# A change to a kernel

A Trainium2 kernel in raw Bass. Each change is traced through the code before it is run; then its result is given, and at the end why.

## The inputs

From the reference program:

~~~python
D_MODEL = 1024
BATCH = 1
SEQ = 256
DEPTH = 2
CHUNK = 64
Q_BLOCK = 128
N_MIXERS = 3
EPS = 1e-6
RET_HEADS = 4
RET_DK = D_MODEL
RET_DV = 2 * D_MODEL
RET_HK = RET_DK // RET_HEADS
RET_HV = RET_DV // RET_HEADS
RET_IN = 2 * RET_DK + 2 * RET_DV
ROPE_BASE = 10000.0
FOX_HEADS = 16
FOX_HD = 64
FOX_W = FOX_HEADS * FOX_HD
FOX_IN = 4 * FOX_W + FOX_HEADS
FOX_FORGET_BIAS = 2.0
GLA_HEADS = 4
GLA_DK = D_MODEL // 2
GLA_DV = D_MODEL
GLA_HK = GLA_DK // GLA_HEADS
GLA_HV = GLA_DV // GLA_HEADS
GLA_RANK = 16
GLA_TAU = 16.0
GLA_IN = 2 * GLA_DK + 2 * GLA_DV + GLA_RANK
MAX_POS_OFFSET = 100000
DEEPNORM_ALPHA = (2.0 * DEPTH) ** 0.25
DEEPNORM_BETA = (8.0 * DEPTH) ** -0.25
LN_EPS = 1e-5
NEG_INF = -1e30
CONV_KERNEL = 31
SHORT_KERNEL = 3
NSA_HEADS = 16
NSA_KV_HEADS = 4
NSA_GROUP = NSA_HEADS // NSA_KV_HEADS
HEAD_DIM = D_MODEL // NSA_HEADS
CMP_BLOCK = 32
CMP_STRIDE = 16
SLC_BLOCK = 64
SLC_TOP_N = 16
SLC_FORCED_LOCAL = 2
FORCE_BONUS = 1e4
WINDOW = 512
NSA_QBLK = 64
def setup_inputs(seed=0):
    out = dict(first_inputs(seed))
    for name, value in second_inputs(seed + 1).items():
        if name != "x":
            out[name + "_2"] = value
    return out
def setup_inputs(seed=0):
    import zlib
    import numpy as np
    out = dict(_drawn_inputs(seed))
    spreads = {}
    factors = {'norm_g': 3.479,
     'fox_b_f': 3.172,
     'fox_q_gain': 8.0,
     'fox_k_gain': 8.0,
     'final_g': 48.484,
     'conf_b_dw_2': 36.952,
     'conf_ln_g_2': 93.876,
     'conf_ln_b_2': 109.505}
    for name, (base, spread) in spreads.items():
        noise = np.random.default_rng([zlib.crc32(name.encode()), seed]).standard_normal(out[name].shape)
        drawn = base * np.exp(spread * noise) if base else spread * noise
        out[name] = __import__('jax').numpy.asarray(drawn.astype(out[name].dtype))
    for name, factor in factors.items():
        out[name] = (out[name] * factor).astype(out[name].dtype)
    return out
~~~

## The kernel

This version passes the check below. Parts that the changes do not touch are left out, as marked.

~~~python
from contextlib import ExitStack
import numpy as np
import concourse.bass as bass
from concourse import mybir
F32 = mybir.dt.float32
I32 = mybir.dt.int32
ACT = mybir.ActivationFunctionType
ALU = mybir.AluOpType
AX = mybir.AxisListType
P = 128
D = 1024
KB = D // P
T = 256
NT = T // P
# ... lines 15 to 48 left out
V_MB, V_NORM, V_CB, V_CG, V_CBETA, V_SC = 0, 4, 6, 7, 8, 9
# ... lines 50 to 53 left out
C_IDENT, C_INV = 0, 128
# ... lines 55 to 70 left out
    half = RHK // 2
# ... lines 72 to 85 left out
    for at, name in ((V_NORM, "norm_g"), (V_CB, "conf_b_dw_2"), (V_CG, "conf_ln_g_2"), (V_CBETA, "conf_ln_b_2")):
# ... lines 87 to 94 left out
    half = np.tile(0.5 * np.eye(QUAD, dtype=np.float32), (STACK, 1))
# ... lines 96 to 110 left out
CHUNK_AT = {key: n for n, key in enumerate(PLAN)}
PRE = len(PLAN)
SHIFT, SCALE, GATE = range(3)
MOD_ROWS = KB // 2
# ... lines 115 to 131 left out
MOD_AT = {what: at for at, (kind, what) in enumerate(LOADS) if kind == "mod"}
# ... lines 133 to 183 left out
OUT_BANKS = {"ret_out": "ret_y", "fox_out": "fox_y", "conf_out": "conf_y", "ffn_down": "ffn_y", "sc_out": "sc_y"}
TOKEN_MAJOR = ("ret_v", "ret_g", "fox_q", "fox_k", "fox_v")
BANKS = bank_plan()
BANK_AT = {(name, i): n for n, (name, i, _) in enumerate(BANKS)}
NBANK = 8
# ... lines 189 to 212 left out
def build(nc, t, out):
# ... lines 214 to 217 left out
    with ctx:
        def sb(name, shape, dt=F32):
            return ctx.enter_context(nc.sbuf_tensor(name, shape, dt))
        def sem(name):
            return ctx.enter_context(nc.semaphore(name))
# ... lines 223 to 227 left out
        xr = sb("xr", [P, 2, KB, T], F32R)
# ... lines 229 to 238 left out
        in_scale = sb("in_scale", [P, KB])
        in_shift = sb("in_shift", [P, KB])
# ... lines 241 to 266 left out
        psum = ctx.enter_context(nc.psum_tensor("psum", [P, NBANK, 512], F32))
        def region(at, *shape):
            n = int(np.prod(shape))
            v = R[:, at:at + n]
# ... lines 271 to 275 left out
        ident = const[:, C_IDENT:C_IDENT + P]
# ... lines 277 to 279 left out
        def split_region(at, *shape):
            n = int(np.prod(shape))
            return [H[:, at + i * n:at + (i + 1) * n].rearrange("p (a b) -> p a b", a=shape[0]) for i in range(2)]
# ... lines 283 to 288 left out
        affine_t = region(6400, 4, T)
# ... lines 290 to 303 left out
        xn1 = region(8192, NT, D)
# ... lines 305 to 335 left out
        e_x = [[xr[:, i].rearrange("p k t -> p (k t)")[:, q * D:(q + 1) * D].rearrange("p (k t) -> p k t", k=KB)
# ... lines 337 to 356 left out
        weights_used = sem("weights_used")
# ... lines 358 to 366 left out
        bf_loaded = sem("bf_loaded")
        pos_loaded = sem("pos_loaded")
        rows_loaded = sem("rows_loaded")
        final_loaded = sem("final_loaded")
        decay_loaded = sem("decay_loaded")
        bank_filled = sem("bank_filled")
# ... lines 373 to 378 stand in the diff
        ffn_low = sem("ffn_low")
        sc_low = sem("sc_low")
        over_done = sem("over_done")
        emptied = {"A": sem("bank_emptied_by_scalar"), "D": sem("bank_emptied_by_vector")}
        mod_columns = sem("mod_columns")
        sumsq_ready = sem("sumsq_ready")
        root_asked = sem("root_asked")
        root_ready = sem("root_ready")
        xn_ready = sem("xn_ready")
# ... lines 388 to 436 left out
        def cols(w, at, n=COLS):
            return w.rearrange("(k p) n -> p k n", p=P)[:, :, at:at + n]
        def rows(w, at, n=ROWS):
            return w.rearrange("(r p) n -> p r n", p=P)[:, at:at + n, :]
        w_ret, w_fox = t["ret_w_in"][0], t["fox_w_in"][0]
        w_conf, w_sc = t["conf_w_in_2"][0], t["sc_w_in_2"][0]
        COL_SOURCES = {
            "ret_q": (w_ret, 0), "ret_k": (w_ret, D), "ret_v": (w_ret, 2 * D), "ret_g": (w_ret, 2 * D + RV),
            "fox_q": (w_fox, 0), "fox_k": (w_fox, D), "fox_v": (w_fox, 2 * D), "fox_g": (w_fox, 3 * D),
# ... lines 446 to 451 left out
        def as_cols(flat, n):
            return flat.rearrange("p (k n) -> p k n", k=n)
# ... lines 454 to 461 left out
        def ring_slot(at):
            s = at % RING
# ... lines 464 to 467 left out
        def pre_load(n):
            name, i = PLAN[n]
            slot = ring_slot(loaded_at(n))
            if name in COL_SOURCES:
                w, at = COL_SOURCES[name]
                width = chunk_width(n)
                return as_cols(slot, KB)[:, :, 0:width], cols(w, at + COLS * i, width)
            blocks = chunk_blocks(n)
            return as_rows(slot, ROWS)[:, 0:blocks, :], rows(ROW_SOURCES[name], ROWS * i, blocks)
# ... lines 477 to 484 left out
        def released(u):
            if unit_counted(u):
                return weights_used, sum(unit_counted(v) for v in range(u + 1))
            return bank_filled, unit_bank(u) + 1
        def used_units(n):
# ... lines 490 to 492 left out
            if name in COL_SOURCES:
                w = chunk_width(n)
                narrow = None if w == COLS else (lambda a: as_cols(a, 4)[:, :, 0:w])
                return [(0, narrow), (1, narrow)]
            blocks = chunk_blocks(n)
            return [(h, None) for h in range(2)] if blocks > 2 else [(0, None)]
# ... lines 499 to 501 left out
        def expert_unit_released(e, j, half):
            if j < 2 * PAIRS:
                if half == 0:
                    return weights_used, e * EXPERT_UNITS_COUNTED + PRE_UNITS_COUNTED + j + 1
# ... lines 506 to 520 left out
        def sweeps(eng, body, before=None, again=None, after=None):
# ... lines 522 to 538 left out
        def _(sp):
            def load(at):
# ... lines 541 to 556 left out
                sp.dma_start(dst, src).then_inc(slot_filled[at % RING], 16)
            def stack(g):
                sp.wait_ge(emptied["D"], emptied_by(BANK_AT["conf_a", g])[1])
                blocks = slice(2 * g, 2 * g + 2)
                sp.dma_start(u_rows[blocks].rearrange("k p x -> p k x"), u_pad[:, blocks, :]).then_inc(rows_out[g], 16)
# ... lines 562 to 613 left out
        def _(pe):
            mm = nc.tensor.matmul
            def take_bank(name, i):
                n = BANK_AT[name, i]
                if n >= NBANK:
                    who, count = emptied_by(n - NBANK)
                    pe.wait_ge(emptied[who], count)
                return psum[:, n % NBANK, :]
            def wait_emptied(name, i):
                who, count = emptied_by(BANK_AT[name, i])
                pe.wait_ge(emptied[who], count)
            def unit(n, half, view):
                pe.wait_ge(unit_ready, 2 * n + half + 1)
                return [view(units[:, (2 * n + half) % UNITS, i, :]) for i in range(2)]
            def product(dst, left, right, first, last):
                mm(dst, left[0], right[0], start=first, stop=False)
                mm(dst, left[0], right[1], start=False, stop=False)
                return mm(dst, left[1], right[0], start=False, stop=last)
            def transpose_in(name, src, ready=None):
                banks = [take_bank(name, g) for g in range(4)]
                for tt in range(NT):
                    if ready is not None:
                        ready(tt)
                    for g in range(4):
                        for j in range(2):
                            last = nc.tensor.transpose(banks[g][:, j * T + tt * P:j * T + (tt + 1) * P],
                                                       src[:, tt, (2 * g + j) * P:(2 * g + j + 1) * P], ident)
                        if tt == NT - 1:
                            last.then_inc(bank_filled, 1)
            def token_chunk(name, i, ready=None):
                n = CHUNK_AT[name, i]
                banks = [take_bank(name, NT * i + tt) for tt in range(NT)]
                for half in range(2):
                    w = unit(n, half, lambda a: as_cols(a, 4))
                    for tt in range(NT):
                        for k in range(4):
                            kk = 4 * half + k
                            if ready is not None and tt == 0 and k % 2 == 0:
                                ready(kk // 2)
                            left = [xr[:, h, kk, tt * P:(tt + 1) * P] for h in range(2)]
                            last = product(banks[tt], left, [a[:, k, :] for a in w], kk == 0, kk == KB - 1)
                        if half == 1:
                            last.then_inc(bank_filled, 1)
                    if half == 0:
                        last.then_inc(weights_used, 1)
            def feature_chunk(name, i, ready=None):
                n = CHUNK_AT[name, i]
                w = [unit(n, half, lambda a: as_cols(a, 4)) for half in range(2)]
                for g in range(chunk_width(n) // (2 * P)):
                    b = take_bank(name, 2 * i + g)
                    for j in range(2):
                        c = slice((2 * g + j) * P, (2 * g + j + 1) * P)
                        for k in range(KB):
                            if ready is not None and (g, j, k % 2) == (0, 0, 0):
                                ready(k // 2)
                            last = product(b[:, j * T:(j + 1) * T], [a[:, k % 4, c] for a in w[k // 4]],
                                           [xr[:, h, k, :] for h in range(2)], k == 0, k == KB - 1)
                    last.then_inc(bank_filled, 1)
            def out_product(name, src, blocks, ready, between=None):
                banks = [take_bank(OUT_BANKS[name], i) for i in range(4)]
                def block(k, tt, w, cs=(0, 1)):
                    for c in cs:
                        last = product(banks[2 * tt + c], [a[:, k, tt * P:(tt + 1) * P] for a in src],
                                       [a[:, k % 2, c * 512:(c + 1) * 512] for a in w], k == 0, k == blocks - 1)
                        if k == blocks - 1:
                            last.then_inc(bank_filled, 1)
                    return last
                def weights(k):
                    return unit(CHUNK_AT[name, k // ROWS], k % ROWS // 2, lambda a: as_rows(a, 2))
                tail = blocks % ROWS + ROWS if blocks % ROWS else ROWS
                for k in range(blocks - tail):
                    if k == ROWS and between is not None:
                        between()
                    if k % 2 == 0:
                        ready(k // 2)
# ... lines 689 to 691 left out
                    if k % 2 == 1:
                        last.then_inc(weights_used, 1)
                w = {}
                for tt, cs in ((0, (0, 1)), (1, (0,)), (1, (1,))):
                    for k in range(blocks - tail, blocks):
                        if tt == 0 and k % 2 == 0:
                            ready(k // 2)
                            w[k // 2] = weights(k)
                        last = block(k, tt, w[k // 2], cs)
                        if cs == (1,) and k % 2 == 1 and k < blocks - 1:
                            last.then_inc(weights_used, 1)
            def transpose_scaled(name, z, n):
                banks = [take_bank(name, g) for g in range(4)]
                for tt in range(NT):
                    for g in range(4):
                        if g % 2 == 0:
                            pe.wait_ge(scaled, 4 * n + 2 * tt + g // 2 + 1)
                        for j in range(2):
                            last = nc.tensor.transpose(banks[g][:, j * T + tt * P:j * T + (tt + 1) * P],
                                                       z[:, tt, (2 * g + j) * P:(2 * g + j + 1) * P], ident)
                        if tt == NT - 1:
                            last.then_inc(bank_filled, 1)
            def mod_sum(layer, j):
                b = take_bank("mod_sum", SUMS.index((layer, j)))
                pe.wait_ge(mod_summed, MODS.index((layer, j, 1)) + 1)
                acc = mod_acc[layer, j]
                if j == GATE:
                    for c in range(2):
                        if c:
                            b = take_bank("mod_sum_high", layer)
                        mm(b, ones, acc[:, c * 512:(c + 1) * 512], start=True, stop=True).then_inc(bank_filled, 1)
                else:
                    for m in range(KB):
                        last = mm(b[:, m:m + 1], acc[:, m * P:(m + 1) * P], ones[:, 0:1], start=True, stop=True)
                    last.then_inc(bank_filled, 1)
# ... lines 727 to 729 left out
            transpose_in("x0T", xn, lambda tt: pe.wait_ge(xn_ready, tt + 1))
            mod_sum(0, SHIFT)
            for name in ("ret_q", "ret_k"):
                for c in range(2):
                    feature_chunk(name, c, (lambda g: pe.wait_ge(affine_low, g + 1)) if (name, c) == ("ret_q", 0) else None)
            for c in range(4):
                if c == 3:
                    mod_sum(0, GATE)
                token_chunk("ret_v", c)
            def ret_scores(h):
                b = take_bank("ret_s", h)
# ... lines 741 to 744 left out
                last.then_inc(bank_filled, 1)
            def ret_read(h):
                wait_emptied("ret_s", h)
                p, cols_h = dec_p[:, h % 2, :], slice(h * RHV, (h + 1) * RHV)
                b = take_bank("ret_o", 2 * h)
                mm(b, p[:, 0:P], rv[:, 0, cols_h], start=True, stop=True).then_inc(bank_filled, 1)
                b = take_bank("ret_o", 2 * h + 1)
                mm(b, p[:, P:2 * P], rv[:, 0, cols_h], start=True, stop=False)
                mm(b, p[:, 2 * P:3 * P], rv[:, 1, cols_h], start=False, stop=True).then_inc(bank_filled, 1)
            for c in range(2):
                if c == 1:
                    mod_sum(1, SCALE)
                token_chunk("ret_g", c)
# ... lines 758 to 760 left out
            token_chunk("ret_g", 2)
# ... lines 762 to 768 left out
            token_chunk("ret_g", 3)
            def ret_turn(h):
                pe.wait_ge(ret_u_ready, 2 * (h + 1))
                for g in range(2 * h, 2 * h + 2):
                    b = take_bank("ret_uT", g)
                    for j in range(2):
                        for tt in range(NT):
                            last = nc.tensor.transpose(b[:, j * T + tt * P:j * T + (tt + 1) * P],
                                                       rg[:, tt, (2 * g + j) * P:(2 * g + j + 1) * P], ident)
                    last.then_inc(bank_filled, 1)
            ret_turn(0)
            ret_read(3)
# ... lines 781 to 788 stand in the diff
                for k in range(KB):
                    f = b[:, 2 * tt * FH:2 * (tt + 1) * FH]
                    mm(f, xr[:, 0, k, tt * P:(tt + 1) * P], wf_r[:, k, :], start=(k == 0), stop=False)
                    last = mm(f[:, 0:FH], xr[:, 1, k, tt * P:(tt + 1) * P], wf_r[:, k, 0:FH], start=False, stop=(k == KB - 1))
            last.then_inc(bank_filled, 1)
            token_chunk("fox_q", 1)
            for c in range(2):
                token_chunk("fox_k", c)
            for c in range(2):
                token_chunk("fox_v", c)
# ... lines 799 to 803 left out
            b = take_bank("fox_cum", 0)
            for at in (0, QUAD):
                rows_at = b[at:at + FH]
# ... lines 807 to 809 left out
            last.then_inc(bank_filled, 1)
            wait_emptied("fox_q", 3)
# ... lines 812 to 814 left out
            def fox_scores(h):
                b = take_bank("fox_s", h)
# ... lines 817 to 823 left out
                last.then_inc(bank_filled, 1)
            def fox_turn(h):
                b = take_bank("fox_pT", h)
                pe.wait_ge(probs_ready, h + 1)
                for j in range(3):
                    last = nc.tensor.transpose(b[:, j * P:(j + 1) * P], prob[:, h % 2, j * P:(j + 1) * P], ident)
                last.then_inc(bank_filled, 1)
            def fox_read(pair):
                b = take_bank("fox_o", pair)
                wait_emptied("fox_pT", 2 * pair + 1)
                for j in range(2):
                    h = 2 * pair + j
                    p, o, f = probT[:, h % 4, :], b[FD * j:FD * (j + 1), :], slice(h * FD, (h + 1) * FD)
                    mm(o[:, 0:T], fv[:, 0, f], p[:, 0:T], start=True, stop=False)
                    last = mm(o[:, P:T], fv[:, 1, f], p[:, T:3 * P], start=False, stop=True)
                last.then_inc(bank_filled, 1)
# ... lines 840 to 855 left out
            for n, k8 in enumerate(CONV_BY_TENSOR):
                b = take_bank("conf_taps", k8)
# ... lines 858 to 863 left out
                last.then_inc(bank_filled, 1)
            for g in range(4):
                tt, half = g // 2, g % 2
                b = take_bank("conf_cT", g)
# ... lines 868 to 872 left out
                for j in range(4):
                    last = nc.tensor.transpose(b[:, j * P:(j + 1) * P], conv[:, 4 * half + j, tt * P:(tt + 1) * P], ident)
                last.then_inc(bank_filled, 1)
# ... lines 876 to 888 left out
            b = take_bank("routeT", 0)
# ... lines 890 to 893 left out
            last.then_inc(bank_filled, 1)
            wait_emptied("routeT", 0)
            b = take_bank("route", 0)
            for tt in range(NT):
                last = nc.tensor.transpose(b[:, tt * NE:(tt + 1) * NE], scoresT[:, tt * P:(tt + 1) * P], ident[0:NE, 0:NE])
            last.then_inc(bank_filled, 1)
            chosen = rt[:, 9]
            pe.wait_ge(mask_ready, 1)
            b = take_bank("rank", 0)
# ... lines 903 to 906 left out
            mm(b[:, 2 * NE:3 * NE], ones, chosen[:, 1, :], start=False, stop=True).then_inc(bank_filled, 1)
            pe.wait_ge(emptied["A"], ALL_EMPTIED["A"])
# ... lines 909 to 927 left out
            def wide_product(e, q, j, first=False):
# ... lines 929 to 931 left out
                elif j == 0:
                    pe.wait_ge(gather_emptied, e + 1)
                pe.wait_ge(gate_emptied if j % 2 == 0 else up_emptied, e * PAIRS + j // 2 + 1)
                for half in range(2):
                    if first and half == 1:
                        pe.wait_ge(gather_emptied, 1)
                    w = expert_unit(e, q, j, half, lambda a: as_cols(a, 4))
                    for k in range(4):
                        kk = 4 * half + k
                        last = product(b, [a[:, kk, :] for a in e_x[q]], [a[:, k, :] for a in w], kk == 0, kk == KB - 1)
                    last.then_inc(weights_used if half == 0 else gu_filled, 1)
            def expert(e, q, more, number):
# ... lines 944 to 946 left out
                def turn_hidden(c):
                    pe.wait_ge(up_emptied, e * PAIRS + c + 3)
                    b = turn_bank(turn_index(c, more, number))
                    for j in range(4):
                        last = nc.tensor.transpose(b[:, j * P:(j + 1) * P],
                                                   e_ht[:, (q * PAIRS + c) % 2, j * P:(j + 1) * P], ident)
                    last.then_inc(turn_filled, 1)
                for j in range(1, 2 * PAIRS):
# ... lines 955 to 957 left out
                    elif j == 3:
# ... lines 959 to 965 left out
                def down(k, c, w):
                    return product(psum[:, c, :], [a[:, k, :] for a in e_h],
                                   [a[:, k % 2, c * 512:(c + 1) * 512] for a in w], k == 0, k == EB - 1)
                def scatter(c):
                    for tt in range(NT):
                        for part in range(2):
                            last = mm(psum[:, 2 * tt + c, :], e_selT[:, tt * P:(tt + 1) * P],
# ... lines 973 to 975 left out
                for k in range(EB):
                    if k == 2 * ROWS:
                        if by_matmul(e, more, number):
                            b = turn_bank(PAIRS - 1)
                            pe.wait_ge(sel_ready, matmul_returns(e, number) + 2)
                            for tt in range(NT):
                                last = nc.tensor.transpose(b[:, tt * P:(tt + 1) * P], e_sel[q][:, tt, :], ident)
# ... lines 983 to 994 left out
                    elif k % 2 == 1 and k < EB - 1:
                        last.then_inc(weights_used, 1)
                if late:
                    last.then_inc(down_first, 1)
                for k, w in late.items():
# ... lines 1000 to 1003 left out
                    if k % 2 == 1 and k < EB - 1:
                        last.then_inc(weights_used, 1)
# ... lines 1006 to 1020 left out
        def _(act):
# ... lines 1022 to 1033 left out
            def bank(name, i):
                n = BANK_AT[name, i]
                act.wait_ge(bank_filled, n + 1)
                return psum[:, n % NBANK, :]
            def pairs(b):
                return b.rearrange("p (j n) -> p j n", j=2)
            def wait_emptied(name, i):
                who, count = emptied_by(BANK_AT[name, i])
                act.wait_ge(emptied[who], count)
            split = [0]
            def highs_until(n):
                for m in range(split[0], n + 1):
                    parts = used_units(m)
                    for half, narrow in parts:
                        if m == 0 and half == 0:
                            act.wait_ge(first_half, 16)
                        elif m < PRE:
                            act.wait_ge(slot_filled[loaded_at(m) % RING], 16 * (loaded_at(m) // RING + 1))
                        else:
                            act.wait_ge(half_filled[expert_slot(2 * (m - PRE) + half)], 16)
                        if 2 * m + half >= UNITS:
                            act.wait_ge(*released(2 * m + half - UNITS))
                        src, dst = unit_parts(m, half)
                        if narrow:
# ... lines 1058 to 1065 stand in the diff
                                         accum_out=sumsq[:, tt:tt + 1]).then_inc(sumsq_ready, 1)
            def affine(i):
                for g in range(4):
                    b = pairs(bank(f"x{i}T", g))
                    n = 4 * i + g
                    if n >= 2:
                        act.wait_ge(affine_low, n - 1)
                    for j in range(2):
                        k = 2 * g + j
# ... lines 1075 to 1080 stand in the diff
                for tt in range(NT):
                    i = ROOTS.index(f"{name}_{tt}")
                    act.wait_ge(root_ready, i + 1)
                    for half in range(2):
                        part = z[:, tt, half * 512:(half + 1) * 512]
                        act.wait_ge(centred, 4 * n + 2 * tt + half + 1)
                        nc.scalar.activation(part, part, ACT.Identity, scale=root_out[:, i % 2, 0:1]).then_inc(scaled, 1)
            def shifted_high(name, dst, n):
                for g in range(4):
                    b = pairs(bank(name, g))
                    for j in range(2):
                        k = 2 * g + j
                        last = nc.scalar.activation(dst[:, k, :], b[:, j, :], ACT.Identity, bias=vec[:, k, V_LB + n:V_LB + n + 1])
                    last.then_inc(bank_high, 1)
            def high_in(name, dst, n=4, first=0):
                for g in range(first, n):
                    nc.scalar.copy(dst[:, 2 * g:2 * g + 2, :], pairs(bank(name, g))).then_inc(bank_high, 1)
# ... lines 1098 to 1100 left out
            square_rows(xn)
# ... lines 1102 to 1107 left out
            affine(0)
# ... lines 1109 to 1117 left out
            for c in range(4):
                for tt in range(NT):
                    nc.scalar.copy(rv[:, tt, c * 512:(c + 1) * 512], bank("ret_v", 2 * c + tt)
                                   ).then_inc(emptied["A"], 1)
                highs_until(CHUNK_AT["ret_v", c] + 2)
            def ret_scale(h):
                act.wait_ge(root_ready, ROOTS.index(f"ret{h}") + 1)
                wait_emptied("ret_o", 2 * h + 1)
                for tt in range(NT):
                    u = rg[:, tt, h * RHV:(h + 1) * RHV]
                    nc.scalar.activation(u, u, ACT.Identity, scale=root_out[:, ROOTS.index(f"ret{h}") % 2, tt:tt + 1]
                                         ).then_inc(ret_u_ready, 1)
            for c in range(4):
# ... lines 1131 to 1133 left out
                for tt in range(NT):
                    nc.scalar.activation(rg[:, tt, c * 512:(c + 1) * 512], bank("ret_g", 2 * c + tt), ACT.Silu
                                         ).then_inc(emptied["A"], 1)
                if c == 1:
                    act.dma_start(decay, t["decay"].rearrange("p (h n) -> p h n", h=RH)).then_inc(decay_loaded, 16)
                if c < 3:
                    highs_until(CHUNK_AT["ret_g", c] + 2)
            high_in("ret_uT", ruT[0], 6)
            highs_until(CHUNK_AT["ret_g", 3] + 2)
# ... lines 1143 to 1151 stand in the diff
                    for tt in range(NT):
                        i = 2 * c + tt
                        n = 4 * s + i
                        b = bank(name, i)
                        if n >= 2:
                            act.wait_ge(fox_sq_used, n - 1)
                        nc.scalar.activation(fsq[:, n % 2, :], b, ACT.Square).then_inc(fox_sq, 1)
                    highs_until(CHUNK_AT[name, c] + 2)
                if s == 0:
# ... lines 1161 to 1163 left out
                    nc.scalar.activation(logf_t[:, 1, :], logf_t[:, 1, :], ACT.Ln, bias=1.0).then_inc(logf_mid, 1)
            for c in range(2):
                for tt in range(NT):
                    nc.scalar.copy(fv[:, tt, c * 512:(c + 1) * 512], bank("fox_v", 2 * c + tt)
                                   ).then_inc(emptied["A"], 1)
                highs_until(CHUNK_AT["fox_v", c] + 2)
            for c in range(2):
                for g in range(2 * c, 2 * c + 2):
                    nc.scalar.activation(fgT[:, 2 * g:2 * g + 2, :], pairs(bank("fox_g", g)), ACT.Silu
                                         ).then_inc(emptied["A"], 1)
                if c == 0:
                    highs_until(CHUNK_AT["fox_g", c] + 2)
            for g in range(4):
                for odd in range(2):
                    last = nc.scalar.activation(fqT[odd][:, 2 * g:2 * g + 2, :], pairs(bank("fox_qT", g)), ACT.Identity,
                                                scale=qk_gain[:, odd:odd + 1])
                last.then_inc(emptied["A"], 1)
            for i in range(FH + 2):
                if i < FH:
                    act.wait_ge(logits_ready, i + 1)
                    if i >= 2:
                        act.wait_ge(bank_filled, BANK_AT["fox_pT", i - 2] + 1)
                    b = bank("fox_s", i)
                    nc.scalar.activation(prob[:, i % 2, 0:P], b[:, 0:P], ACT.Exp,
                                         bias=mx[:, i % 2, 0:1], accum_out=rsum[:, i % 2, 0:1])
                    nc.scalar.activation(prob[:, i % 2, P:3 * P], b[:, P:3 * P], ACT.Exp,
                                         bias=mx[:, i % 2, 1:2], accum_out=rsum[:, i % 2, 1:2]).then_inc(emptied["A"], 1)
                if i >= 2:
                    h = i - 2
                    if h >= 4:
                        act.wait_ge(bank_filled, BANK_AT["fox_o", (h - 4) // 2] + 1)
                    nc.scalar.copy(probT[:, h % 4, :], bank("fox_pT", h)[:, 0:3 * P]).then_inc(emptied["A"], 1)
# ... lines 1196 to 1198 left out
            square_rows(xn1, lambda tt: wait_emptied("fox_y", 2 * tt + 1))
# ... lines 1200 to 1204 left out
            def take_taps(k8):
                nc.scalar.activation(conv[:, k8, :], bank("conf_taps", k8)[:, 0:T], ACT.Identity,
                                     bias=vec[:, k8, V_CB:V_CB + 1]).then_inc(emptied["A"], 1)
            high_in("x2T", xr[:, 0])
            highs_until(CHUNK_AT["fox_out", 1] + 2)
            for c in range(2):
                for i in range(2):
                    nc.scalar.activation(half_gate[:, c, 2 * i:2 * i + 2, :], pairs(bank("conf_g", 2 * c + i)), ACT.Tanh,
                                         scale=0.5).then_inc(emptied["A"], 1)
# ... lines 1214 to 1218 left out
            for g in range(4):
                b = pairs(bank("conf_nT", g))
                if g >= 2:
                    act.wait_ge(conf_low, g - 1)
                tmp = pairs(conf_t[:, g % 2, :])
                for j in range(2):
                    k = 2 * g + j
                    last = nc.scalar.activation(tmp[:, j, :], b[:, j, :], ACT.Silu,
                                                scale=vec[:, k, V_CG:V_CG + 1], bias=vec[:, k, V_CBETA:V_CBETA + 1])
                last.then_inc(emptied["A"], 1)
            highs_until(CHUNK_AT["conf_out", 1] + 1)
            scale_rows("mix0", z_mix0, 0)
            shifted_high("x3T", xr[:, 0], 0)
            highs_until(CHUNK_AT["conf_out", 1] + 2)
            for c in range(6):
                for i in range(2 * c, min(2 * c + 2, FB // 2)):
                    if c >= 2:
                        wait_emptied("ffn_up", i - 4)
                    nc.scalar.activation(ffn_s[:, c % 2, 2 * (i % 2):2 * (i % 2) + 2, :], pairs(bank("ffn_gate", i)),
                                         ACT.Silu).then_inc(emptied["A"], 1)
# ... lines 1239 to 1245 left out
            shifted_high("x4T", xr[:, 0], 1)
# ... lines 1247 to 1249 left out
            for c in range(2):
                for i in range(2):
                    nc.scalar.copy(sc_c[:, c, 2 * i:2 * i + 2, :], pairs(bank("sc_c", 2 * c + i))
                                   ).then_inc(emptied["A"], 1)
# ... lines 1254 to 1257 left out
            for g in range(4):
                b = pairs(bank("x5T", g))
                for j in range(2):
                    k = 2 * g + j
                    last = nc.scalar.activation(x5T[:, k, :], b[:, j, :], ACT.Identity, bias=vec[:, k, V_LB + 2:V_LB + 3])
                last.then_inc(emptied["A"], 1)
# ... lines 1264 to 1269 left out
            def high(e, q, j):
# ... lines 1271 to 1280 left out
            def expert(e, q, more, number):
                def turned(c):
# ... lines 1283 to 1305 left out
                if by_matmul(e, more, number):
                    for c in range(2):
# ... lines 1308 to 1311 left out
                        nc.scalar.copy(e_y[0][:, c * 512:(c + 1) * 512], psum[:, c, :]).then_inc(down_high, 1)
                else:
                    act.wait_ge(down_filled, e + 1)
                    nc.scalar.copy(y_row, psum[:, 0:2, :].rearrange("p b n -> p (b n)")).then_inc(down_emptied, 1)
# ... lines 1316 to 1326 left out
            nc.scalar.copy(e_x[0][0][:, 0:4, :], psum[:, 0, :].rearrange("p (k t) -> p k t", k=4)).then_inc(first_high, 1)
            act.wait_ge(gather_filled, 1)
            nc.scalar.copy(e_x[0][0][:, 4:8, :], psum[:, 1, :].rearrange("p (k t) -> p k t", k=4)).then_inc(gather_high, 1)
            sweeps(act, expert, start_second)
        @block.gpsimd
        def _(pool):
# ... lines 1333 to 1335 left out
            for n, name in enumerate(ROOTS):
# ... lines 1337 to 1340 left out
                if name == "mix1_1":
# ... lines 1342 to 1344 left out
                    for k in range(2):
                        for tt in range(NT):
                            at = bass.IndirectOffsetOnAxis(place[:, k, tt:tt + 1], 0)
                            nc.gpsimd.indirect_dma_start(x_rows.rearrange("e p d -> (e p) d"), at, x[:, tt, :], None
# ... lines 1349 to 1351 left out
                    for k in range(2):
                        if k == 1:
                            pool.wait_ge(returned, NT)
                        for tt in range(NT):
                            at = bass.IndirectOffsetOnAxis(back[:, k, tt:tt + 1], 0)
                            nc.gpsimd.indirect_dma_start(x[:, tt, :], None, y_rows.rearrange("e p d -> (e p) d"), at
# ... lines 1358 to 1361 left out
        def _(dve):
            v = nc.vector
            steps = [0]
            def step(ins):
                steps[0] += 1
                ins.then_inc(vector_step, 1)
                dve.wait_ge(vector_step, steps[0])
            def bank(name, i):
                n = BANK_AT[name, i]
                dve.wait_ge(bank_filled, n + 1)
                return psum[:, n % NBANK, :]
            def pairs(b):
                return b.rearrange("p (j n) -> p j n", j=2)
            def wait_emptied(name, i):
                who, count = emptied_by(BANK_AT[name, i])
                dve.wait_ge(emptied[who], count)
            def low(dst, src, high):
                return v.tensor_tensor(dst, src, high.bitcast(F32), ALU.subtract)
            split = [0]
            def low_half(m, half):
                dve.wait_ge(unit_high, 2 * m + half + 1)
                src, dst = unit_parts(m, half)
                low(dst[1], src, dst[0]).then_inc(unit_ready, 1)
            def lows_until(n):
                for m in range(split[0], n + 1):
                    parts = used_units(m)
                    for half, narrow in parts:
# ... lines 1389 to 1392 left out
                        low(dst[1], src, dst[0]).then_inc(unit_ready, 3 - len(parts))
                split[0] = max(split[0], n + 1)
            def low_in(name, dst, n=4, first=0):
                for g in range(first, n):
                    dve.wait_ge(bank_high, high_count(BANK_AT[name, g]))
                    low(dst[1][:, 2 * g:2 * g + 2, :], pairs(bank(name, g)), dst[0][:, 2 * g:2 * g + 2, :]
                        ).then_inc(emptied["D"], 1)
            xr_parts = [xr[:, 0], xr[:, 1]]
            def ask_root(name, src, scale, eps):
                n = ROOTS.index(name)
                w = ROOT_WIDTH.get(name, NT)
                v.tensor_scalar(root_in[:, n % 2, 0:w], src, scale, eps, ALU.mult, ALU.add).then_inc(root_asked, 1)
# ... lines 1405 to 1427 left out
            def modulation(layer, j, half):
                at = MOD_AT[layer, j, half]
                n = SUMS.index((layer, j))
                w = as_rows(ring_slot(at), MOD_ROWS)
                acc = mod_acc[layer, j]
                if half == 0 and n >= 2:
                    before = SUMS[n - 1 if (layer, j) == (1, GATE) else n - 2]
                    name, i = ("mod_sum_high", before[0]) if before[1] == GATE else ("mod_sum", SUMS.index(before))
                    dve.wait_ge(bank_filled, BANK_AT[name, i] + 1)
                dve.wait_ge(slot_filled[at % RING], 16 * (at // RING + 1))
                for k in range(MOD_ROWS):
                    scale = c_act[:, MOD_ROWS * half + k:MOD_ROWS * half + k + 1]
                    if half == 0 and k == 0:
                        last = v.tensor_scalar(acc, w[:, k, :], scale, None, ALU.mult)
                    else:
                        last = v.scalar_tensor_tensor(acc, w[:, k, :], scale, acc, ALU.mult, ALU.add)
# ... lines 1444 to 1459 left out
                    wait_emptied("mod_sum_high", layer)
                else:
                    v.tensor_tensor(mod_col[:, layer, j * KB:(j + 1) * KB], bank("mod_sum", n)[:, 0:KB],
                                    vec[:, :, V_MB + 2 * layer + j], ALU.add).then_inc(emptied["D"], 1)
                    wait_emptied("mod_sum", n)
            def rms(name, n, tt):
# ... lines 1466 to 1473 stand in the diff
                v.scalar_tensor_tensor(in_scale[:, :], mod_col[:, i, KB:2 * KB], 1.0, vec[:, :, V_NORM + i], ALU.add, ALU.mult
                                       ).then_inc(mod_columns, 1)
            def split_affine(i):
                for g in range(4):
                    wait_emptied(f"x{i}T", g)
# ... lines 1479 to 1486 stand in the diff
                    v.tensor_tensor(xi, xi, y_tmp[:, i % 2, :], ALU.add).then_inc(emptied["D"], 1)
            angles()
            dve.wait_ge(c_ready, 1)
            modulation(0, SCALE, 0)
            modulation(0, SCALE, 1)
            normalise("rms0", 0, xn)
# ... lines 1493 to 1499 left out
            split_affine(0)
            lows_until(1)
            dve.wait_ge(trig_ready, 1)
            for name, dst in (("ret_q", rq), ("ret_k", rk)):
                for h in range(RH):
                    b = pairs(bank(name, h))
# ... lines 1506 to 1526 left out
            def ret_decay(h):
# ... lines 1528 to 1530 left out
                if h >= 2:
                    dve.wait_ge(bank_filled, BANK_AT["ret_o", 2 * (h - 2) + 1] + 1)
# ... lines 1533 to 1563 left out
                                           ).then_inc(emptied["D"], 1)
                wait_emptied("ret_o", 2 * h + 1)
            for h in range(RH - 1):
                ret_head(h)
            low_in("ret_uT", ruT, 2)
            ret_head(RH - 1)
            low_in("ret_uT", ruT, 6, 2)
# ... lines 1571 to 1579 stand in the diff
                dve.wait_ge(small_loaded, 6 * 16)
                dve.wait_ge(bf_loaded, 16)
                f3 = f.rearrange("p (t h) -> p t h", t=NT)
                b = bank("fox_f", 0)[:, 0:2 * NT * FH].rearrange("p (t j h) -> p t j h", t=NT, j=2)
                step(v.tensor_tensor(f3, b[:, :, 0, :], bf_row[:, :].unsqueeze(1).to_broadcast([P, NT, FH]), ALU.add))
                v.tensor_tensor(f3, f3, b[:, :, 1, :], ALU.add).then_inc(emptied["D"], 1)
                wait_emptied("fox_f", 0)
# ... lines 1587 to 1610 left out
            unit_heads("fox_q", "fq", fq_tok, 0)
# ... lines 1612 to 1622 left out
            v.tensor_copy(ident_r, ident)
            v.tensor_tensor(pick_r, ident[:, 0:FH], ident[:, QUAD:QUAD + FH], ALU.add)
# ... lines 1625 to 1631 left out
            for g in range(4):
                v.tensor_copy(fkT[:, 2 * g:2 * g + 2, :], pairs(bank("fox_kT", g))).then_inc(emptied["D"], 1)
            for i in range(FH + 3):
# ... lines 1635 to 1649 left out
                if i >= 4 and i % 2 == 0:
# ... lines 1651 to 1654 left out
                    low(fuT[1][:, g, :], u, fuT[0][:, g, :]).then_inc(emptied["D"], 1)
            lows_until(CHUNK_AT["fox_out", 1] + 1)
            gated_residual("fox_y")
# ... lines 1658 to 1667 left out
            def diagonals(n):
                k8 = CONV_BY_TENSOR[n]
                if n >= DIAGS:
                    dve.wait_ge(bank_filled, BANK_AT["conf_taps", k8 - DIAGS] + 1)
# ... lines 1672 to 1691 left out
            for c in range(2):
                lows_until(CHUNK_AT["conf_g", c] + 2)
                for g in range(2 * c, 2 * c + 2):
                    wait_emptied("conf_g", g)
                    v.scalar_tensor_tensor(u_pad[:, 2 * g:2 * g + 2, TAPS - 1:TAPS - 1 + T], half_gate[:, c, 2 * (g % 2):2 * (g % 2) + 2, :],
                                           1.0, pairs(bank("conf_a", g)), ALU.add, ALU.mult).then_inc(emptied["D"], 1)
# ... lines 1698 to 1753 left out
            def shifted_low(name, dst, n):
                for g in range(4):
                    dve.wait_ge(bank_high, high_count(BANK_AT[name, g]))
# ... lines 1757 to 1776 left out
            for c in range(6):
                lows_until(CHUNK_AT["ffn_gate", c] + 2)
                for i in range(2 * c, min(2 * c + 2, FB // 2)):
# ... lines 1780 to 1785 left out
                    low(ffn_h[1][:, 2 * i:2 * i + 2, :], pairs(h), ffn_h[0][:, 2 * i:2 * i + 2, :]).then_inc(ffn_low, 1)
# ... lines 1787 to 1794 left out
            for c in range(2):
                lows_until(CHUNK_AT["sc_c", c] + 2)
                for g in range(2 * c, 2 * c + 2):
                    wait_emptied("sc_c", g)
                    v.tensor_tensor(ch[:, 2 * g:2 * g + 2, STAPS - 1:], sc_c[:, c, 2 * (g % 2):2 * (g % 2) + 2, :],
                                    pairs(bank("sc_h", g)), ALU.mult).then_inc(emptied["D"], 1)
# ... lines 1801 to 1808 left out
                for g in range(2 * c, 2 * c + 2):
                    u = sc_t[:, 2 * (g % 2):2 * (g % 2) + 2, :]
                    v.tensor_tensor(u, u, pairs(bank("sc_b", g)), ALU.mult).then_inc(emptied["D"], 1)
                    wait_emptied("sc_b", g)
                    step(v.tensor_copy(sc_uT[0][:, 2 * g:2 * g + 2, :], u))
                    low(sc_uT[1][:, 2 * g:2 * g + 2, :], u, sc_uT[0][:, 2 * g:2 * g + 2, :]).then_inc(sc_low, 1)
# ... lines 1815 to 1880 left out
            def low_unit(e, q, j):
                for half in range(2):
                    dve.wait_ge(unit_high, e * (2 * PER_EXPERT) + 2 * (PRE + j) + half + 1)
                    dst, src = expert_unit_parts(q, j, half, 1)
                    low(dst, src, expert_unit_parts(q, j, half, 0)[0]).then_inc(unit_ready, 1)
# ... lines 1886 to 1894 left out
            def expert(e, q, more, number):
# ... lines 1896 to 1906 left out
                def turned(c):
# ... lines 1908 to 1911 left out
                for c in range(PAIRS):
# ... lines 1913 to 1917 left out
                    v.tensor_tensor(e_ht[:, (q * PAIRS + c) % 2, :], e_s[:, (q * PAIRS + c) % 2, :],
                                    psum[:, 4 + (q * 2 * PAIRS + 2 * c + 1) % 4, :], ALU.mult).then_inc(up_emptied, 1)
# ... lines 1920 to 1936 left out
                if by_matmul(e, more, number):
                    for c in range(2):
                        dve.wait_ge(down_high, 2 * n + c + 1)
                        cs = slice(c * 512, (c + 1) * 512)
                        low(e_y[1][:, cs], psum[:, c, :], e_y[0][:, cs]).then_inc(down_low if c == 0 else down_emptied, 1)
# ... lines 1942 to 2030 left out
~~~

## The check

Each version is built for the chip and then run in the instruction-level simulator with its race detector on. The run must end, and the outputs must be finite and agree with the reference within bounds. A version can fail by a data race, a semaphore race, a deadlock, NaN or inf, wrong values, a read of memory that it has not written, or a refusal by the build. The simulator fills memory that was never written with NaN and refuses most reads of bytes that still belong to an earlier tile.

## Change 1, to the kernel above

~~~diff
--- before.py
+++ after.py
@@ -373,6 +373,7 @@
         unit_high = sem("unit_high")
         unit_ready = sem("unit_ready")
         affine_low = sem("affine_low")
+        affine_even = sem("affine_even")
         bank_high = sem("bank_high")
         wf_ready = sem("wf_ready")
         conf_low = sem("conf_low")
@@ -781,8 +782,34 @@
             for h in range(1, RH - 1):
                 ret_turn(h)
             out_product("ret_out", ruT, RV // P, lambda g: wait_emptied("ret_uT", g), lambda: ret_turn(RH - 1))
-            transpose_in("x1T", xn1, lambda tt: pe.wait_ge(xn_ready, NT + tt + 1))
-            token_chunk("fox_q", 0, lambda g: pe.wait_ge(affine_low, 4 + g + 1))
+            turned = [take_bank("x1T", g) for g in range(4)]
+            def turn_tile(tt):
+                pe.wait_ge(xn_ready, NT + tt + 1)
+                for i in range(2):
+                    for j in range(4):
+                        last = nc.tensor.transpose(turned[2 * tt + i][:, j * P:(j + 1) * P],
+                                                   xn1[:, tt, (4 * i + j) * P:(4 * i + j + 1) * P], ident)
+                    last.then_inc(bank_filled, 1)
+            turn_tile(0)
+            n = CHUNK_AT["fox_q", 0]
+            banks = [take_bank("fox_q", tt) for tt in range(NT)]
+            w = []
+            for tt in range(NT):
+                for half in range(2):
+                    if tt == 0:
+                        if half == 1:
+                            turn_tile(1)
+                        w.append(unit(n, half, lambda a: as_cols(a, 4)))
+                    for k in range(4):
+                        kk = 4 * half + k
+                        if k % 2 == 0:
+                            pe.wait_ge(affine_low, 4 + 4 * tt + kk // 2 + 1)
+                        last = product(banks[tt], [xr[:, h, kk, tt * P:(tt + 1) * P] for h in range(2)],
+                                       [a[:, k, :] for a in w[half]], kk == 0, kk == KB - 1)
+                    if half == 1:
+                        last.then_inc(bank_filled, 1)
+                    elif tt == 1:
+                        last.then_inc(weights_used, 1)
             b = take_bank("fox_f", 0)
             pe.wait_ge(wf_ready, 2)
             for tt in range(NT):
@@ -1058,8 +1085,8 @@
                             src, dst = narrow(src), [narrow(d) for d in dst]
                         nc.scalar.copy(dst[0], src).then_inc(unit_high, 3 - len(parts))
                 split[0] = max(split[0], n + 1)
-            def square_rows(junk, ready=None):
-                for tt in range(NT):
+            def square_rows(junk, ready=None, tiles=range(NT)):
+                for tt in tiles:
                     if ready is not None:
                         ready(tt)
                     nc.scalar.activation(junk[:, tt, :], x[:, tt, :], ACT.Square, scale=float(D) ** -0.5,
@@ -1075,6 +1102,17 @@
                         last = nc.scalar.activation(affine_t[:, 2 * (g % 2) + j, :], b[:, j, :], ACT.Identity,
                                                     scale=in_scale[:, k:k + 1], bias=in_shift[:, k:k + 1])
                     last.then_inc(emptied["A"], 1)
+            def affine_tile(tt, blocks):
+                at = slice(tt * P, (tt + 1) * P)
+                for g in blocks:
+                    b = bank("x1T", 2 * tt + g // 2)
+                    if tt == 0 or g >= 2:
+                        act.wait_ge(affine_low, 4 + 4 * tt + g - 1)
+                    for j in range(2):
+                        k = 2 * g + j
+                        last = nc.scalar.activation(affine_t[:, 2 * (g % 2) + j, at], b[:, (k % 4) * P:(k % 4 + 1) * P], ACT.Identity,
+                                                    scale=in_scale[:, k:k + 1], bias=in_shift[:, k:k + 1])
+                    last.then_inc(affine_even if g % 2 == 0 else emptied["A"], 1)
             def wait_mod_columns(i):
                 act.wait_ge(mod_columns, i + 1)
             def scale_rows(name, z, n):
@@ -1143,9 +1181,12 @@
             ret_scale(RH - 1)
             high_in("ret_uT", ruT[0], 8, 6)
             highs_until(CHUNK_AT["ret_out", 3] + 1)
-            square_rows(xn1, lambda tt: wait_emptied("ret_y", 2 * tt + 1))
+            square_rows(xn1, lambda tt: wait_emptied("ret_y", 2 * tt + 1), [0])
             wait_mod_columns(1)
-            affine(1)
+            affine_tile(0, range(2))
+            square_rows(xn1, lambda tt: wait_emptied("ret_y", 2 * tt + 1), [1])
+            affine_tile(0, range(2, 4))
+            affine_tile(1, range(4))
             highs_until(CHUNK_AT["ret_out", 3] + 2)
             for s, name in enumerate(("fox_q", "fox_k")):
                 for c in range(2):
@@ -1466,8 +1507,8 @@
                 dve.wait_ge(sumsq_ready, NT * n + tt + 1)
                 ask_root(f"{name}_{tt}", sumsq[:, tt:tt + 1], 1.0, RMS_EPS)
                 return root(f"{name}_{tt}")[:, 0:1]
-            def normalise(name, n, dst):
-                for tt in range(NT):
+            def normalise(name, n, dst, tiles=range(NT)):
+                for tt in tiles:
                     v.tensor_scalar(dst[:, tt, :], x[:, tt, :], rms(name, n, tt), None, ALU.mult).then_inc(xn_ready, 1)
             def input_affine(i):
                 v.tensor_copy(in_shift[:, :], mod_col[:, i, 0:KB])
@@ -1479,8 +1520,18 @@
                     a, high = affine_t[:, 2 * (g % 2):2 * (g % 2) + 2, :], xr[:, 0, 2 * g:2 * g + 2, :]
                     step(v.tensor_copy(high, a))
                     low(xr[:, 1, 2 * g:2 * g + 2, :], a, high).then_inc(affine_low, 1)
-            def gated_residual(name):
-                for i in range(4):
+            def split_tile(tt, blocks):
+                at = slice(tt * P, (tt + 1) * P)
+                for g in blocks:
+                    if g % 2 == 0:
+                        dve.wait_ge(affine_even, 2 * tt + g // 2 + 1)
+                    else:
+                        wait_emptied("x1T", 2 * tt + g // 2)
+                    a, high = affine_t[:, 2 * (g % 2):2 * (g % 2) + 2, at], xr[:, 0, 2 * g:2 * g + 2, at]
+                    step(v.tensor_copy(high, a))
+                    low(xr[:, 1, 2 * g:2 * g + 2, at], a, high).then_inc(affine_low, 1)
+            def gated_residual(name, banks=range(4)):
+                for i in banks:
                     xi = x[:, i // 2, (i % 2) * 512:(i % 2 + 1) * 512]
                     step(v.tensor_tensor(y_tmp[:, i % 2, :], bank(name, i), gate[:, (i % 2) * 512:(i % 2 + 1) * 512],
                                          ALU.mult))
@@ -1571,9 +1622,13 @@
             lows_until(CHUNK_AT["ret_out", 1])
             low_in("ret_uT", ruT, 8, 6)
             lows_until(CHUNK_AT["ret_out", 3] + 1)
-            gated_residual("ret_y")
-            normalise("rms1", 1, xn1)
-            split_affine(1)
+            gated_residual("ret_y", range(3))
+            normalise("rms1", 1, xn1, [0])
+            gated_residual("ret_y", [3])
+            split_tile(0, range(2))
+            normalise("rms1", 1, xn1, [1])
+            split_tile(0, range(2, 4))
+            split_tile(1, range(4))
             lows_until(CHUNK_AT["ret_out", 3] + 2)
             f = logf_t[:, 0, :]
             def forget_gates():
~~~

### Trace

1. Hunks in order.
- A semaphore `affine_even` is added.
- PE: `transpose_in("x1T")` and `token_chunk("fox_q", 0)` are replaced by `turn_tile` (token-tile-major layout of x1T banks 0..3) and an inlined chunk ordered tt then half. It uses banks fox_q 0/1, `bank_filled`, `weights_used` and `affine_low`.
- ACT: `square_rows` gains `tiles`. `affine_tile` is new (affine_t, in_scale, x1T banks). The rms1 sequence is interleaved.
- DVE: `normalise` gains `tiles` and `gated_residual` gains `banks`. `split_tile` is new (affine_t, xr). The sequence is ret_y 0..2, normalise 0, ret_y 3, split (0; 0,1), normalise 1, split (0; 2,3), split (1; 0..3).

2. Does the new x1T layout agree between writer and reader? `turned[2 * tt + i]` column block j holds feature block 4i+j. The reader uses bank `2 * tt + g // 2` and columns `(k % 4) * P` with k=2g+j. For g=1, j=1: k=3, bank 2tt, block 3; i=0, j=3 wrote that. For g=2, j=0: k=4, bank 2tt+1, block 0; i=1, j=0 wrote that. For tt=1, g=3, j=1: k=7, bank 3, block 3. Four blocks of 128 fp32 fill one 2 KiB bank. The layout agrees.

3. Are the bank counts kept? `bank_filled` rises for x1T 0, 1 in `turn_tile(0)`, then 2, 3 in `turn_tile(1)`, then fox_q 0 (tt=0, half 1) and fox_q 1. No fox_q increment falls before x1T 3, so the order is that of the bank numbers. `emptied["A"]` gets one increment at g=1 and one at g=3 per tile, four in all as in `affine(1)`. Each follows every activation that reads its bank. `emptied["D"]` still runs ret_y 0, 1, 2, 3.

4. `affine_even`: ACT increments at (0,0), (0,2), (1,0), (1,2). DVE waits `2 * tt + g // 2 + 1` = 1, 2, 3, 4. Only ACT raises it. Odd g waits on x1T bank 2tt+g//2 being emptied. These match.

5. `affine_low` is 4 after layer 0. `split_tile` raises it to 8 for tile 0 and 12 for tile 1. PE waits `4 + 4 * tt + kk // 2 + 1`: 5, 6, 7, 8, then 9 to 12. kk=0,1 needs g=0, which gives 5. Both halves xr[:,0] and xr[:,1] are written by then, since the increment sits on the low subtraction after a `step` on the high copy. The fox_f products follow on PE after the wait for 12.

6. Can ACT overwrite affine_t before DVE has read it? Waits are `4 + 4 * tt + g - 1`. Tile 0: g=0 waits 3 and g=1 waits 4, so layer 0's last readers of slots 0,1 and 2,3 are finished. g=2 waits 5 (split (0,0) done) and g=3 waits 6. Tile 1 g=0 and g=1 have no wait. They write columns 128..255 of slots whose last readers in those columns are layer 0's, closed by the wait for 4. DVE may still read columns 0..127 for (0,2) or (0,3); those bytes are disjoint. Tile 1 g=2 waits 9 and g=3 waits 10, after (1,0) and (1,1). All reuse is covered.

7. Does a wait cycle exist?
- ACT square tile 0 waits for ret_y 1 emptied; DVE does 0..2 without ACT.
- DVE normalise 0 waits `sumsq_ready` 3, which ACT then gives. `xn_ready` becomes 3.
- PE turns tile 0, having finished ret_out, and gives x1T 0 and 1.
- ACT runs (0,0), (0,1), needing at most affine_low 4.
- DVE does ret_y 3, already filled, then split (0,0), (0,1) to reach 6.
- ACT square tile 1 waits for ret_y 3, done; DVE normalise 1 follows, `xn_ready` 4.
- PE uses 5 and 6, then turns tile 1. DVE split (0,2), (0,3) needs only bank x1T 1 and ACT waits 5 and 6. The count reaches 8.
- Tile 1 follows. No cycle shows.

8. Does `take_bank("fox_q", tt)`, now taken before tile 1 is turned, wait on something later? fox_q 0 and 1 appear to be eight banks after ret_y 0 and 1 (`bank_plan` is left out, but the fill order ret_y, x1T, fox_q implies it). DVE has emptied these before normalise 0. fox_q 0 stays open as an accumulation group while `turn_tile(1)` writes x1T 2 and 3. Those are other banks, so by the Trainium skill's PSUM page their clearing of written bits does not touch it.

9. Weight units: `unit(n, 0)` is taken before `turn_tile(1)` and `unit(n, 1)` after. DVE prepared them with `lows_until(CHUNK_AT["ret_out", 3] + 1)` before the residual. Half 0 is last read at tt=1, and `elif tt == 1: last.then_inc(weights_used, 1)` is on that last product. Half 1 is last read at the product that fills fox_q 1, as in `token_chunk`. The later release of half 0 delays only the `highs_until(CHUNK_AT[name, c] + 2)` of the fox_q loop, which stands after all of `affine_tile`, so it blocks nothing upstream.

10. The x, sumsq and xn1 order: tile 0's square reads x[:,0] after ret_y 1's add and DVE reads it after sumsq. The add for bank 2 writes x[:,1]. Tile 1's square waits for ret_y 3. Junk in xn1[:, tt] precedes DVE's write through `sumsq_ready`. Roots are asked rms1_0, then rms1_1, in ROOTS order. `y_tmp[:, 1]` for i=3 is written after i=1's add has completed, since later `step` waits and the sumsq wait intervene.

11. Earlier affine_t writes: the old `affine(1)` followed the ret_y 3 wait. Now tile 0 may be written while DVE handles ret_y 3 through `y_tmp`. PE readers of older tenants are closed, because x1T 0 filled comes after every ret_out product in PE order and the Trainium skill has matmuls complete in program order. Whether `y_tmp` shares bytes 6400..7423 of R with affine_t is decided in lines left out. No printed line shows an overlap.

12. xr writes: split (0,·) starts after x1T 0 was filled, so all earlier PE reads are over. Split (1,·) writes columns 128..255 while PE reads 0..127. These are disjoint. in_scale is guarded by `wait_mod_columns(1)` before the first `affine_tile`. The DVE calls between residual and split never included `input_affine`, so moving the wait earlier adds no cycle.

13. Legality: PSUM is read by ACT and DVE only, `at` slices are unit step, and the new locals `n`, `w`, `banks` shadow nothing used free in the printed helpers.

14. Weighing: counts, banks and reuse all close. The riskiest new access is ACT's unwaited tile 1 g=0,1 write to affine_t beside DVE reads of tile 0, closed by the `at` column split and the earlier wait for 4. The unseen place of `y_tmp` is the residual risk, as a possible race. The forecast is a pass.

Verdict before the run: it passes the check (chance of passing: 83 in 100).

### Result

The version passed the check. It also gave the right result on a Trainium2 chip.

## Why change 1 passed

A near version failed with a data race:

~~~text
PsumBankConflict: PSUM bank conflict (core 0): PE WRITE(psum) and the earlier Activation READ(psum) both use PSUM bank 4, partitions 0-31, and nothing orders them: the earlier instruction is Activation instruction #100 and engine PE is only synchronized with Activation instructions through #98.
Prior Instruction I-12695 : ACT Activation out=[dt.float32@R_51_set+6656:[[15360, 128], [1, 128]]] in=[dt.float32@psum_set+2304:[[4096, 128], [1, 128]], dt.float32@in_shift_set+5:[[8, 128], [1, 1]], dt.float32@in_scale_set+5:[[8, 128], [1, 1]], 0] func=ActivationFunctionType.Identity  update:S[first_tile_affine]++1
[cut]
~~~

From that version to this one (the hunks that bear on the fault; 2 others are left out):

~~~diff
--- before.py
+++ after.py
@@ -787,9 +786,9 @@
             def turn_tile(tt):
                 pe.wait_ge(xn_ready, NT + tt + 1)
-                for g in range(4):
-                    for j in range(2):
-                        last = nc.tensor.transpose(turned[g][:, j * T + tt * P:j * T + (tt + 1) * P],
-                                                   xn1[:, tt, (2 * g + j) * P:(2 * g + j + 1) * P], ident)
-                    last.then_inc(first_tile_turned if tt == 0 else bank_filled, 1)
+                for i in range(2):
+                    for j in range(4):
+                        last = nc.tensor.transpose(turned[2 * tt + i][:, j * P:(j + 1) * P],
+                                                   xn1[:, tt, (4 * i + j) * P:(4 * i + j + 1) * P], ident)
+                    last.then_inc(bank_filled, 1)
             turn_tile(0)
             n = CHUNK_AT["fox_q", 0]
@@ -1107,16 +1106,12 @@
                 at = slice(tt * P, (tt + 1) * P)
                 for g in blocks:
-                    b = pairs(psum[:, BANK_AT["x1T", g] % NBANK, :])
-                    if tt == 0:
-                        act.wait_ge(first_tile_turned, g + 1)
-                    else:
-                        act.wait_ge(bank_filled, BANK_AT["x1T", g] + 1)
+                    b = bank("x1T", 2 * tt + g // 2)
                     if tt == 0 or g >= 2:
                         act.wait_ge(affine_low, 4 + 4 * tt + g - 1)
                     for j in range(2):
                         k = 2 * g + j
-                        last = nc.scalar.activation(affine_t[:, 2 * (g % 2) + j, at], b[:, j, at], ACT.Identity,
+                        last = nc.scalar.activation(affine_t[:, 2 * (g % 2) + j, at], b[:, (k % 4) * P:(k % 4 + 1) * P], ACT.Identity,
                                                     scale=in_scale[:, k:k + 1], bias=in_shift[:, k:k + 1])
-                    last.then_inc(emptied["A"] if tt == 1 else first_tile_affine, 1)
+                    last.then_inc(affine_even if g % 2 == 0 else emptied["A"], 1)
             def wait_mod_columns(i):
                 act.wait_ge(mod_columns, i + 1)
~~~

The place most likely to break is `turn_tile(1)`: PE transposes the second token tile while ACT may still be reading the first from PSUM.

In the near version, bank `turned[g]` held both tiles at `j * T + tt * P`. Its message shows ACT reading `psum_set+2304` with `in_scale_set+5`. 2304 = 4 × 512 + 256, so this is bank 4, k = 5, g = 2, j = 1 of tile 0, incrementing `first_tile_affine`. Bank 4 is thus x1T 2, and x1T 0 is bank 2. PE had waited for affine_low 6 before `turn_tile(1)`, which proves tile 0's g = 0 and 1 finished, and for xn_ready 4 inside it, which rests on the square of tile 1. Neither covers g = 2: the message has PE synchronized through #98, and the read is #100. The PE writer is likely the `turned[2]` transpose of tile 1; the message names no PE instruction. Different columns do not help: the Trainium skill's PSUM page forbids two engines on one bank × quadrant at once, reads included, and the message reports the conflict by bank and partitions (bank 4, partitions 0-31), not by column.

The passing version writes `turned[2 * tt + i]`. Tile 0 uses banks 2 and 3, and tile 1 uses banks 4 and 5. ACT reads `bank("x1T", 2 * tt + g // 2)`, so late tile 0 reads stay in bank 3 while PE writes 4 and 5. Tile 1 reads wait for their own `bank_filled`. This version also ran right on a chip; the near version on a chip is not run.

The trace in hindsight. The forecast was right. Step 2 established the deciding layout, one tile per bank pair, and step 3 its counts, but only as agreement between writer and reader. No step asked whether `turn_tile(1)` can write a bank that ACT is still reading for tile 0, the fault the near version shows. Step 8's "Those are other banks" compares x1T 2 and 3 with fox_q 0 only, and step 14 ranks affine_t as the riskiest access. Step 11 calls 6400..7423 bytes of R, where they are fp32 element numbers. Step 8 rested on the left-out `bank_plan` and step 11 on the unseen place of `y_tmp`; the pass shows no conflict from either in the simulator's run. The recounted waits (3, 4, 5, 6 for tile 0; 9 and 10 for tile 1; PE 5 to 12) hold.

To carry over. When a PSUM hand-over is split so that PE fills a second tile while another engine still reads the first, list the physical banks each tile uses. Disjoint columns of one bank do not separate them where both tiles lie in the same quadrant, so each such tile needs its own banks or a wait that covers the last read.
